# A change to a kernel

A Trainium2 kernel in Tile for eight cores. Each change is traced through the code before it is run; then its result is given, and at the end why.

## The inputs

From the reference program:

~~~python
D_MODEL = 1024
BATCH = 1
SEQ = 256
DEPTH = 2
PLE_DIM = 256
FOX_HEADS = 8
FOX_HEAD_DIM = 64
FOX_WIDTH = FOX_HEADS * FOX_HEAD_DIM
Q_BLOCK = 128
POOL_WINDOWS = (2, 4, 8, 16)
POOL_GROUPS = 4
POOL_GROUP_DIM = 128
POOL_WIDTH = POOL_GROUPS * POOL_GROUP_DIM
GDN_HEADS = 4
GDN_HEAD_DIM = 128
GDN_WIDTH = GDN_HEADS * GDN_HEAD_DIM
GDN_CONV = 4
GDN_CHUNK = 64
N_BRANCHES = 3
IN_SPLITS = (3 * FOX_WIDTH, FOX_HEADS, POOL_WIDTH, 3 * GDN_WIDTH, GDN_HEADS, GDN_HEADS, GDN_WIDTH, N_BRANCHES * D_MODEL)
IN_WIDTH = sum(IN_SPLITS)
PEER_HEADS = 8
PEER_KEYS = 128
PEER_N_EXPERTS = PEER_KEYS * PEER_KEYS
PEER_QUERY_DIM = 256
PEER_HALF = PEER_QUERY_DIM // 2
PEER_TOPK = 16
PEER_TOKEN_BLOCK = 128
DEEPNORM_ALPHA = (2 * DEPTH) ** 0.25
DEEPNORM_BETA = (8 * DEPTH) ** -0.25
LN_EPS = 1e-5
RMS_EPS = 1e-6
L2_EPS = 1e-6
kernel_name = "hybrid_fox_pool_gdn_peer_deepnorm"
~~~

The reference program's inputs, by name, type and shape, before any split over the cores:

~~~text
x: bfloat16 [1, 256, 1024]
p: bfloat16 [2, 1, 256, 256]
w_in: bfloat16 [2, 1024, 7184]
fox_fb: bfloat16 [2, 8]
pool_w: bfloat16 [2, 4, 128, 128]
pool_scale: bfloat16 [2, 512]
gdn_conv: bfloat16 [2, 4, 1, 1536]
gdn_a_log: bfloat16 [2, 4]
gdn_dt_bias: bfloat16 [2, 4]
gdn_norm: bfloat16 [2, 128]
w_branch: bfloat16 [2, 3, 512, 1024]
w_out: bfloat16 [2, 1024, 1024]
ln1_g: bfloat16 [2, 1024]
ln1_b: bfloat16 [2, 1024]
peer_wq: bfloat16 [2, 1024, 2048]
peer_k1: bfloat16 [2, 8, 128, 128]
peer_k2: bfloat16 [2, 8, 128, 128]
peer_u: bfloat16 [2, 16384, 1024]
peer_v: bfloat16 [2, 16384, 1024]
ple_gate: bfloat16 [2, 1024, 1024]
ple_proj: bfloat16 [2, 256, 1024]
ln2_g: bfloat16 [2, 1024]
ln2_b: bfloat16 [2, 1024]
~~~

## The kernel

This version passes the check below. Parts that the changes do not touch are left out, as marked.

~~~python
from contextlib import ExitStack
import ml_dtypes
import numpy as np
import concourse.bass as bass
from concourse import mybir
BF = mybir.dt.bfloat16
F32 = mybir.dt.float32
U32 = mybir.dt.uint32
A = mybir.AluOpType
AF = mybir.ActivationFunctionType
AXX = mybir.AxisListType.X
ALL = ("core_a", "core_b", "hbm")
PAIR = ("core_a", "core_b")
GROUPS = [list(range(8))]
NL = 2
ALPHA = 4 ** 0.25
NEG = -1e30
def input_shard_spec():
    return {
        "fox_fb": (None, ALL),
        "pool_w": (None, PAIR, None, "hbm"),
        "pool_scale": (None, ALL),
# ... lines 23 to 66 left out
def kernel(tc, ins, outs):
    nc = tc.nc
    V, S, G, T, SP = nc.vector, nc.scalar, nc.gpsimd, nc.tensor, nc.sync
# ... lines 70 to 74 left out
    with ExitStack() as es:
# ... lines 76 to 85 left out
        def sb(shape, dt, name, pool=None, **k):
            return (pool or ap_).tile(shape, dt, name=name, tag=k.pop("tag", name), **k)
        def ps(shape, dt=F32, tag="p"):
            return psum[tag].tile(shape, dt, name="ps_" + tag, tag=tag)
        def exchange(dst, src, **pat):
            with tc.collective(replica_groups=GROUPS, shared_outs=[dst], sems=1) as cc:
                (recv,) = cc.sems
                inc = cc.remote_dma_broadcast_einops(dst, src, remote_sem=recv, **pat)
                cc.wait_inc(recv, inc, acquire=[dst])
        bulk = []
        gate = []
        def load(dst, src, pace=4):
            ins_ = SP.dma_start(out=dst, in_=src)
            ins_ = getattr(ins_, "ins", ins_)
            info = mybir.DependencyInfo(mybir.DependencyClass.Sync, mybir.DependencyReason.DATA)
            if gate:
                tc.add_manual_dep(ins_, gate[-1].name, info, reason="start of a bulk load")
            if len(bulk) >= pace:
                tc.add_manual_dep(ins_, bulk[-pace].name, info, reason="pace of bulk loads")
            bulk.append(ins_)
# ... lines 106 to 108 left out
        def preload(func):
            S.activation(junk[:], half1[:], func)
        def warm(n, tag="t"):
            p = ps([128, 512], tag=tag)
            for _ in range(n):
                T.matmul(p[:], lhsT=wz[:, 0:128], rhs=wz[:], start=True, stop=True)
        AG = dict(repeat="R p f -> S p R f")
        A2A = dict(rearrange="R p S f -> S p R f")
        pid = SP.partition_id()
        h = pid // 2
        xn = sb([128, 2, 1024], BF, "xn", tag="d4")
        for b in range(2):
            SP.dma_start(out=xn[:, b, :], in_=ins["x"][0, b * 128 : b * 128 + 128, :])
        mats = sb([128, 11, 128], BF, "mats", cst)
        S.dma_start(out=mats[:, 0:4, :], in_=mats_d[:, 0:4, :])
        ident, fmask, dmask, tri = (mats[:, i, :] for i in range(4))
        rest0 = us0 = None
        prs = sb([128, 3, NL], BF, "prs", cst)
        prow = sb([24, 128], BF, "prow", cst)
        prowb = sb([12, 128], BF, "prowb", cst)
        G.memset(prowb[:], 0.0)
        w_in = ins["w_in"]
        def load_w_in(l):
            def cols(dst, c0, n):
                load(dst, w_in[l, :, bass.ds(c0, n)].rearrange("(k p) c -> p k c", p=128), 2 if l else 6)
            wfba = sb([128, 8, 3], BF, f"wfba{l}", wp)
            wg = sb([128, 8, 448], BF, f"wg{l}", wp, tag="wg")
            wf = sb([128, 8, 192], BF, f"wf{l}", wp, tag="wf")
            wpl = sb([128, 8, 128], BF, f"wpl{l}", wp, tag="wpl")
            wgt = sb([128, 8, 384], BF, f"wgt{l}", wp, tag="wgt")
            cols(wfba[:, :, 2:3], h + 3596, 1)
            cols(wfba[:, :, 1:2], h + 3592, 1)
            cols(wg[:, :, 0:128], h * 128 + 2568, 128)
            cols(wfba[:, :, 0:1], pid + 1536, 1)
            if l == 0:
                cv = ins["gdn_conv"]
                def cvrow(dst, c0, n):
                    SP.dma_start(out=dst, in_=cv[:, :, 0, bass.ds(c0, n)].rearrange("l j c -> (l j) c"))
                cvrow(prow[0:8, :], h * 128 + 512, 128)
                cvrow(prow[8:16, :], h * 128, 128)
                cvrow(prow[16:24, 0:64], pid * 64 + 1024, 64)
                cvrow(prow[16:24, 64:128], h * 128 - (pid % 2) * 64 + 1088, 64)
                for i, n in enumerate(("fox_fb", "gdn_a_log", "gdn_dt_bias")):
                    S.dma_start(out=prs[:, i, :], in_=ins[n][:, 0:1].rearrange("l o -> o l").partition_broadcast(128))
            cols(wg[:, :, 128:256], h * 128 + 2056, 128)
            cols(wg[:, :, 256:320], pid * 64 + 3080, 64)
            cols(wg[:, :, 320:384], h * 256 - pid * 64 + 3144, 64)
            if l == 0:
                SP.dma_start(out=mats[:, 4:11, :], in_=mats_d[:, 4:11, :])
                for i, n in enumerate(("ln1_g", "ln1_b", "ln2_g", "ln2_b")):
                    SP.dma_start(out=prowb[2 * i : 2 * i + 2, :], in_=ins[n][:, :])
                SP.dma_start(out=prowb[8:10, 0:64], in_=ins["gdn_norm"][:, :])
                SP.dma_start(out=prowb[10:12, 64:128], in_=ins["pool_scale"][:, :])
            for i in range(3):
                cols(wf[:, :, i * 64 : i * 64 + 64], pid * 64 + 512 * i, 64)
            cols(wg[:, :, 384:448], pid * 64 + 3600, 64)
            cols(wpl[:], h * 128 + 1544, 128)
            for i in range(3):
                cols(wgt[:, :, i * 128 : i * 128 + 128], pid * 128 + 4112 + 1024 * i, 128)
            return wfba, wg, wf, wpl, wgt
        w0 = load_w_in(0)
        xo = sb([128, 2, 128], BF, "xo")
        SP.dma_start(out=xo[:], in_=ins["x"][0, :, bass.ds(pid * 128, 128)].rearrange("(b p) c -> p b c", p=128))
        band = sb([128, 2, 256], BF, "band", cst)
        SP.dma_start(out=band[:], in_=band_d[bass.ds((pid // 2) * 256, 256), :].rearrange("(b p) c -> p b c", p=128))
        icnt = sb([128, 256], F32, "icnt", cst)
        SP.dma_start(out=icnt[64:128, :], in_=icnt_d[bass.ds((pid // 2) * 64, 64), :])
        lnr = sb([128, NL, 4, 128], BF, "lnr", cst)
        onesb = sb([128, 1], BF, "onesb", cst)
        V.memset(onesb[:], 1.0)
# ... lines 179 to 182 left out
        identf = sb([128, 128], F32, "identf", cst)
        V.tensor_copy(identf[:], ident)
        nhalf = sb([128, 2], F32, "nhalf", cst)
        G.memset(nhalf[:], -0.5)
        phalf = sb([128, 2], F32, "phalf", cst)
        G.memset(phalf[:], 0.5)
        warm(6)
        hT = sb([128, 8, 256], BF, "hT", tag="hT0")
        for i in range(2):
            p = ps([128, 4, 2, 128], BF, "t")
            for k in range(4):
                for b in range(2):
                    T.transpose(p[:, k, b, :], xn[:, b, (4 * i + k) * 128 : (4 * i + k + 1) * 128], ident)
            (S.copy if i else V.tensor_copy)(hT[:, 4 * i : 4 * i + 4, :], p[:].rearrange("p k b c -> p k (b c)"))
        psc = sb([128, NL, 3], F32, "psc", cst)
        V.tensor_copy(psc[:], prs[:].rearrange("p i l -> p l i"))
        nfb = sb([128, NL], F32, "nfb", cst)
        V.tensor_scalar(nfb[:], psc[:, :, 0], -1.0, None, op0=A.mult)
        nea = sb([128, NL], F32, "nea", cst)
        S.activation(nea[:], psc[:, :, 1], AF.Exp)
        preload(AF.Softplus)
        V.tensor_scalar(nea[:], nea[:], -1.0, None, op0=A.mult)
        prm = sb([128, 24], F32, "prm", cst)
        pprm = ps([128, 24], BF, "g")
        T.transpose(pprm[:], prow[:], ident[0:24, 0:24])
        V.tensor_copy(prm[:], pprm[:])
        def make_diag(l, eng):
            dg = sb([128, 12, 128], BF, "dg")
            eng.tensor_tensor(
                dg[:].rearrange("p (c j) f -> p c j f", c=3),
                ident.unsqueeze(1).unsqueeze(1).to_broadcast([128, 3, 4, 128]),
                prm[:].rearrange("p (c l j) -> p l c j", c=3, l=2)[:, l].unsqueeze(3).to_broadcast([128, 3, 4, 128]),
                op=A.mult,
            )
            return dg
        dg = make_diag(0, G)
        ah = sb([128, 2, 128], F32, "ah0")
        iorep = sb([128, 128, 16], BF, "iorep", cst)
        G.iota(iorep[:], [[1, 128], [0, 16]], base=0, channel_multiplier=0, allow_small_or_imprecise_dtypes=True)
        prmb = sb([128, 12], F32, "prmb", cst)
        zn = sb([128, NL], F32, "zn", cst)
        def late_setup():
            pprm = ps([128, 12], BF, "t")
            T.transpose(pprm[:], prowb[:], ident[0:12, 0:12])
            V.tensor_copy(prmb[:], pprm[:])
            V.tensor_scalar(zn[:], prmb[:, 8:10], 0.5, None, op0=A.mult)
            V.tensor_scalar(ah[:], xo[:], ALPHA, None, op0=A.mult)
        def load_rest_a(l):
            w = {}
            w["wbA"] = sb([128, 8, 128], BF, f"wbA{l}", wp, tag="wbA")
            w["wbB"] = sb([64, 8, 128], BF, f"wbB{l}", wp, tag="wbB")
            wb = ins["w_branch"]
            for n in range(3):
                dst = w["wbB"][:] if n == 2 else w["wbA"][n * 64 : n * 64 + 64]
                load(dst, wb[l, n].rearrange("(r p) c -> p r c", p=64))
            w["wpw"] = sb([128, 64], BF, f"wpw{l}", wp, tag="wpw")
            load(w["wpw"][:], ins["pool_w"][l, 0])
            w["kk"] = sb([128, 2, 128], BF, f"kk{l}", wp, tag="kk")
            load(w["kk"][:, 0], ins["peer_k1"][l, 0])
            load(w["kk"][:, 1], ins["peer_k2"][l, 0])
            w["plp"] = sb([128, 2, 128], BF, f"plp{l}", wp, tag="plp")
            load(w["plp"][:], ins["ple_proj"][l].rearrange("(k p) c -> p k c", p=128))
            w["pin"] = sb([128, 2, 256], BF, f"pin{l}", wp, tag="pin")
            load(w["pin"][:], ins["p"][l, 0].rearrange("(b p) c -> p b c", p=128))
            w["wo"] = sb([128, 8, 128], BF, f"wo{l}", wp, tag="wo")
            load(w["wo"][:], ins["w_out"][l].rearrange("(k p) c -> p k c", p=128))
            return w
        def load_rest_b(l, w):
            w["wq"] = sb([128, 8, 256], BF, f"wq{l}", wp, tag="wq")
            load(w["wq"][:], ins["peer_wq"][l].rearrange("(k p) c -> p k c", p=128))
            w["plg"] = sb([128, 8, 128], BF, f"plg{l}", wp, tag="plg")
            load(w["plg"][:], ins["ple_gate"][l].rearrange("(k p) c -> p k c", p=128))
            return w
        def load_u(l):
            us = []
            for j in range(16):
                u = sb([128, 1024], BF, f"u{l}_{j}", sp_, tag="v")
                load(u[:], ins["peer_u"][l, j * 128 : (j + 1) * 128, :], 3)
                us.append(u)
            return us
        def load_v(l):
            vs = []
            for j in range(16):
                v = sb([128, 1024], BF, f"v{l}_{j}", sp_, tag="v")
                load(v[:], ins["peer_v"][l, j * 128 : (j + 1) * 128, :])
                vs.append(v)
            return vs
        def small(name, n=2, dt=F32):
            return sb([128, n], dt, name)
        def blk(b):
            return slice(b * 128, b * 128 + 128)
        def project(hT, wts):
            wfba, wg, wf, wpl, wgt = wts
            E = {
                "xp": sb([128, 3, 260], BF, "xp"),
                "fqk": sb([64, 2, 256], BF, "fqk"),
                "fv": sb([128, 2, 64], BF, "fv"),
                "xg": sb([128, 2, 128], BF, "xg"),
            }
            G.memset(E["xp"][:, :, 0:3], 0.0)
            def k_(i, lo, hi, tag="p"):
                p = ps([128, 256], tag=tag)
                for k in range(8):
                    T.matmul(p[:, lo:hi], lhsT=wg[:, k, 128 * i : 128 * i + 128], rhs=hT[:, k, lo:hi], start=k == 0, stop=k == 7)
                return lambda: V.tensor_copy(E["xp"][:, i, 3 + lo : 3 + hi], p[:, lo:hi])
            def fqk_(lo, hi):
                p = ps([64, 2, 256])
                for i in range(2):
                    for k in range(8):
                        T.matmul(p[:, i, lo:hi], lhsT=wf[:, k, i * 64 : i * 64 + 64], rhs=hT[:, k, lo:hi], start=k == 0, stop=k == 7)
                        if hi - lo > 128 and k == 3:
                            yield
                    if i == 0:
                        yield
                yield
                S.copy(E["fqk"][:, :, lo:hi], p[:, :, lo:hi])
            def fv_(bs):
                p = ps([128, 2, 64])
                for b in bs:
                    for k in range(8):
                        T.matmul(p[:, b, :], lhsT=hT[:, k, blk(b)], rhs=wf[:, k, 128:192], start=k == 0, stop=k == 7)
                return lambda: V.tensor_copy(E["fv"][:, bs[0] :, :] if bs[-1] else E["fv"][:, 0:1, :], p[:, bs[0] : bs[-1] + 1, :])
            def xg_(bs):
                p = ps([128, 2, 128])
                for b in bs:
                    for k in range(8):
                        T.matmul(p[:, b, :], lhsT=hT[:, k, blk(b)], rhs=wpl[:, k, :], start=k == 0, stop=k == 7)
                    if b == 0 and len(bs) > 1:
                        yield
                yield
                V.tensor_copy(E["xg"][:, bs[0] : bs[-1] + 1, :], p[:, bs[0] : bs[-1] + 1, :])
            E.update(k=k_, fqk_=fqk_, fv_=fv_, xg_=xg_)
            return E
        def early(E):
            for i in range(3):
                E["k"](i, 0, 128)()
            yield
            for _ in E["fqk_"](0, 128):
                pass
            E["fv_"]((0,))()
            for _ in E["xg_"]((0,)):
                pass
        def mixer(l, hT, ah, wts, dg, rest, E):
            wfba, wg, wf, wpl, wgt = wts
            L = {"rest": rest, "us": us0}
            lo = 128 if l else 0
            bs = (1,) if l else (0, 1)
            def proj(dst, w, c0, n, ks=range(8)):
                for k in ks:
                    T.matmul(dst, lhsT=w[:, k, c0 : c0 + n], rhs=hT[:, k, :], start=k == 0, stop=k == 7)
            def fill_gen():
                c = E["k"](2, lo, 256)
                yield
                c()
                yield from E["fqk_"](lo, 256)
                pcv = ps([128, 256])
                for j in range(4):
                    T.matmul(pcv[:], lhsT=dg[:, 8 + j, :], rhs=xp[:, 2, j : j + 256], start=j == 0, stop=j == 3)
                yield
                thv = sb([128, 256], F32, "thv")
                S.activation(thv[:], pcv[:], AF.Tanh, scale=0.5)
                fvc = E["fv_"](bs)
                yield
                V.scalar_tensor_tensor(vT[:], thv[:], 1.0, pcv[:], op0=A.add, op1=A.mult)
                fvc()
                pS = ps([128, 3, 128], F32, "t")
                T.matmul(pS[:, 0, :], lhsT=fqk[:, 0, blk(0)], rhs=fqk[:, 1, blk(0)], start=True, stop=False)
                T.matmul(pS[:, 0, :], lhsT=ident, rhs=fmask, start=False, stop=False)
                gcol(pS[:, 0, :], 0, tri, 0, stop=True)
                T.matmul(pS[:, 1, :], lhsT=fqk[:, 0, blk(1)], rhs=fqk[:, 1, blk(0)], start=True, stop=False)
                gcol(pS[:, 1, :], 0, tri, 0, stop=True)
                yield
                T.matmul(pS[:, 2, :], lhsT=fqk[:, 0, blk(1)], rhs=fqk[:, 1, blk(1)], start=True, stop=False)
                T.matmul(pS[:, 2, :], lhsT=ident, rhs=fmask, start=False, stop=False)
                gcol(pS[:, 2, :], 0, ones[:], 0)
                gcol(pS[:, 2, :], 0, tri, 1, stop=True)
# ... lines 359 to 374 left out
                pz = ps([64, 256])
                proj(pz[:], wg, 384, 64, range(4))
                yield
                V.reciprocal(fs[:], fs[:])
                prn = sb([128, 3, 128], BF, "prn")
                V.tensor_scalar(prn[:, 0, :], pr[:, 0, :], fs[:, 0:1], None, op0=A.mult)
                V.tensor_scalar(prn[:, 1:3, :], pr[:, 1:3, :], fs[:, 1:2], None, op0=A.mult)
                proj(pz[:], wg, 384, 64, range(4, 8))
                yield
                thz = sb([64, 256], F32, "thz")
# ... lines 385 to 388 left out
                pP = ps([128, 3, 128], BF, "t")
                for i in range(3):
                    T.transpose(pP[:, i, :], prn[:, i, :], ident)
                yield
                V.scalar_tensor_tensor(zg[:], thz[:], 1.0, pz[:], op0=A.add, op1=A.mult)
                pool = sb([128, 256], BF, "pool")
                S.copy(pool[:], ppo[:])
                pTt = sb([128, 3, 128], BF, "pTt")
                V.tensor_copy(pTt[:], pP[:])
                if l == 0:
                    late_setup()
                G.tensor_scalar(zg[:], zg[:], zn[0:64, l : l + 1], None, op0=A.mult)
                for n in range(3):
                    pg = ps([128, 256])
                    proj(pg[:], wgt, n * 128, 128, range(4))
                    yield
                    if n == 0:
                        pl1 = sb([128, 256], BF, "pl1")
                        pO = ps([64, 256], tag="t")
                        T.matmul(pO[:, 0:128], lhsT=fv[:, 0, :], rhs=pTt[:, 0, :], start=True, stop=True)
                        T.matmul(pO[:, 128:256], lhsT=fv[:, 0, :], rhs=pTt[:, 1, :], start=True, stop=False)
                        T.matmul(pO[:, 128:256], lhsT=fv[:, 1, :], rhs=pTt[:, 2, :], start=False, stop=True)
                        pmx = ps([128, 256], tag="t")
                        T.matmul(pmx[64:128, :], lhsT=L["rest"]["wpw"][:], rhs=pool[:], start=True, stop=True)
                        yield
                        S.copy(pl1[0:64, :], pO[:])
                        V.scalar_tensor_tensor(pl1[64:128, :], pmx[64:128, :], prmb[64:128, 10 + l : 11 + l], icnt[64:128, :], op0=A.mult, op1=A.mult)
                        L["ag1"] = sb([128, 8, 256], BF, "ag1", tag="a4")
# ... lines 417 to 420 left out
                    L["gates"] = n
                L["uts"] = []
                pg = prep_peer(l, L["rest"], L)
                for j in range(16):
                    if j == 0:
                        next(pg, None)
                        yield
                    if j == 3:
                        next(pg, None)
                    L["ut"](L["act_only"] or j % 2 == 0)
                    yield
            def ut_step(on_act, defer=False):
                j = len(L["uts"])
                ut = sb([128, 8, 128], BF, f"ut{l}_{j}", up, tag="ut")
                p = ps([128, 8, 128], BF, "t")
                for k in range(8):
                    T.transpose(p[:, k, :], L["us"][j][:, k * 128 : (k + 1) * 128], ident)
                L["uts"].append(ut)
                ev = lambda: (S.copy if on_act else V.tensor_copy)(ut[:], p[:])
                return ev if defer else ev()
            L["ut"] = ut_step
            L["act_only"] = False
            fg = fill_gen()
            def fill(n):
                for _ in range(n):
                    if next(fg, "end") == "end":
                        break
            vT = sb([128, 256], BF, "vT")
            fqk, fv, xg, xp = E["fqk"], E["fv"], E["xg"], E["xp"]
            r = sb([128, 2, 128], BF, "rv")
            zg = sb([64, 256], F32, "zg")
            thg = sb([128, 3, 256], F32, "thg")
            if l == 0:
                warm(5)
            pf = ps([128, 2, 3], tag="g")
            for b in range(2):
                for k in range(8):
                    T.matmul(pf[:, b, :], lhsT=hT[:, k, blk(b)], rhs=wfba[:, k, :], start=k == 0, stop=k == 7)
            X = sb([128, 2, 2], F32, "spx")
            V.tensor_scalar(X[:, 1, :], pf[:, :, 2], psc[:, l, 2:3], None, op0=A.add)
# ... lines 461 to 474 left out
            if l:
                gate.append(getattr(xc, "ins", xc))
                L["us"] = load_u(l)
                load_rest_b(l, L["rest"])
            def gcol(dst, kind, mat, b, start=False, stop=False):
                for i in range(2):
                    T.matmul(dst, lhsT=ghl[:, i, kind, b : b + 1].to_broadcast([128, 128]), rhs=mat, start=start and i == 0, stop=stop and i == 1)
# ... lines 482 to 485 left out
            def conv_mm(i):
                pc = ps([128, 256], tag="g")
                for j in range(4):
                    T.matmul(pc[:], lhsT=dg[:, 4 * i + j, :], rhs=xp[:, i, j : j + 256], start=j == 0, stop=j == 3)
                return pc
            def conv_act(i, pc):
                th = sb([128, 256], F32, f"thk{i}")
                S.activation(th[:], pc[:], AF.Tanh, scale=0.5)
                V.scalar_tensor_tensor(kq[:, i, :], th[:], 1.0, pc[:], op0=A.add, op1=A.mult)
# ... lines 495 to 533 left out
            BT = sb([128, 7, 2, 128], BF, "BT", tag="d4")
# ... lines 535 to 608 left out
            on = sb([128, 2, 64], BF, "on")
# ... lines 610 to 613 left out
            for b in range(2):
                T.transpose(pon[:, blk(b)], on[:, b, :], ident)
            pl2 = sb([64, 256], BF, "pl2")
            V.tensor_tensor(pl2[:], pon[:], zg[:], op=A.mult)
            ag2 = sb([64, 8, 256], BF, "ag2", tag="c4")
            exchange(ag2[:], pl2[:], **AG)
            while "ag1" not in L:
                fill(1)
            def branch(w, a, lo, hi):
                p = ps([128, 256], tag="g")
                for R in range(8):
                    T.matmul(p[:], lhsT=w[lo:hi, R, :], rhs=a[lo:hi, R, :], start=R == 0, stop=R == 7)
                return p
            while L.get("gates", -1) < 1:
                fill(1)
            m0 = sb([128, 256], F32, "m0")
            m1 = sb([128, 256], F32, "m1")
            p = branch(rest["wbA"], L["ag1"], 0, 64)
            V.scalar_tensor_tensor(m0[:], thg[:, 0, :], 1.0, p[:], op0=A.add, op1=A.mult)
            p = branch(rest["wbA"], L["ag1"], 64, 128)
            V.scalar_tensor_tensor(m1[:], thg[:, 1, :], 1.0, p[:], op0=A.add, op1=A.mult)
            V.tensor_tensor(m0[:], m0[:], m1[:], op=A.add)
            while L.get("gates", -1) < 2:
                fill(1)
            while len(L["uts"]) < 2:
                fill(1)
            p = branch(rest["wbB"], ag2, 0, 64)
            m2 = sb([128, 256], F32, "m2", tag="thv")
            V.scalar_tensor_tensor(m2[:], thg[:, 2, :], 1.0, p[:], op0=A.add, op1=A.mult)
            mg = sb([128, 256], BF, "mg")
            V.tensor_tensor(mg[:], m0[:], m2[:], op=A.add)
            mT = sb([128, 8, 256], BF, "mT", tag="b4")
            exchange(mT[:], mg[:], **AG)
            fill(4)
            y = sb([128, 2, 128], F32, "y")
            for b in range(2):
                p = ps([128, 128], tag="g")
                for k in range(8):
                    T.matmul(p[:], lhsT=mT[:, k, blk(b)], rhs=rest["wo"][:, k, :], start=k == 0, stop=k == 7)
                V.scalar_tensor_tensor(y[:, b, :], p[:], 0.5, ah[:, b, :], op0=A.mult, op1=A.add)
            L["fill"] = fill
            return y, L
        def ln_core(l, which, y, bs, gap):
            n = len(bs)
            b0 = bs[0]
            st = sb([128, 2, 6], F32, f"lnst{b0}")
            for i, b in enumerate(bs):
                V.bn_stats(st[:, i, :], y[:, b, :])
            sta = sb([128, 8, 12], F32, f"lnsta{b0}")
            exchange(sta[:, :, 0 : 6 * n], st[:, 0:n].rearrange("p a b -> p (a b)"), **AG)
            gap()
            mv = sb([128, 2, 2], F32, f"lnmv{b0}")
            for i in range(n):
                V.bn_aggr(mv[:, i, :], sta[:, :, 6 * i : 6 * i + 6])
            rstd = small(f"lnrstd{b0}")
            V.tensor_scalar(rstd[:, 0:n], mv[:, 0:n, 1], 1e-5, None, op0=A.add)
            G.tensor_tensor(rstd[:, 0:n], rstd[:, 0:n], nhalf[:, 0:n], op=A.pow)
            xh = sb([128, 2, 128], F32, f"xh{b0}")
            for i, b in enumerate(bs):
                V.tensor_scalar(xh[:, i, :], y[:, b, :], mv[:, i, 0:1], rstd[:, i : i + 1], op0=A.subtract, op1=A.mult)
            return xh
        def ln_rows(l, which, n):
            return [lnr[:, l, 2 * which + i, :].unsqueeze(1).to_broadcast([128, n, 128]) for i in range(2)]
        def ln_T(l, which, xh, n):
            p = [ps([128, 128], tag="g") for _ in range(n)]
            for i in range(n):
                T.transpose(p[i][:], xh[:, i, :], identf[:])
            c = which * 4 + l
            return p, prmb[:, c : c + 1], prmb[:, c + 2 : c + 3]
        def ln1(l, y, L):
            def gap():
                L["act_only"] = True
                L["fill"](3)
                warm(2, "p")
                L["act_only"] = False
            xh = ln_core(l, 0, y, (0, 1), gap)
            fill = L["fill"]
            p, g, b_ = ln_T(l, 0, xh, 2)
            hT = sb([128, 8, 256], BF, "hT", tag="hT1")
            hL = sb([128, 8, 256], BF, "hL", tag="a4")
            hls = []
            for b in range(2):
                hl = sb([128, 2, 128], BF, f"hl{b}", tag=("pl1", "hl1")[b])
                hx = sb([128, 128], F32, f"hx{b}", tag=("m1", "zg")[b])
                S.activation(hl[:, 0], p[b][:], AF.Identity, scale=g, bias=b_)
                V.tensor_scalar(hx[:], p[b][:], g, b_, op0=A.mult, op1=A.add)
                V.tensor_tensor(hl[:, 1], hx[:], hl[:, 0], op=A.subtract)
                hls.append(hl)
            dst = [(hL if c else hT)[:, :, 128 * b : 128 * b + 128] for b in range(2) for c in range(2)]
            with tc.collective(replica_groups=GROUPS, shared_outs=dst, sems=4) as cc:
                sems = cc.sems
                incs = [cc.remote_dma_broadcast_einops(dst[i], hls[i // 2][:, i % 2, :], remote_sem=sems[i], **AG) for i in range(4)]
                for i in range(4):
                    cc.wait_inc(sems[i], incs[i], acquire=[dst[i]])
            fill(2)
            warm(1, "p")
            ah = sb([128, 2, 128], F32, "ah", tag="ah1")
            rows = ln_rows(l, 0, 2)
            G.tensor_tensor(ah[:], xh[:], rows[0], op=A.mult)
            G.tensor_tensor(ah[:], ah[:], rows[1], op=A.add)
            return hT, ah, hL
        def ln2_block(l, y, b, last, hT, ah):
            xh = ln_core(l, 1, y, (b,), lambda: None)
            yield
            rows = ln_rows(l, 1, 1)
            if last:
                hf = sb([128, 128], F32, f"hf32{b}")
                V.tensor_tensor(hf[:], xh[:, 0], lnr[:, l, 2, :], op=A.mult)
                hb = sb([128, 128], BF, f"hb{b}")
                V.tensor_tensor(hb[:], hf[:], lnr[:, l, 3, :], op=A.add)
                fin = sb([128, 8, 128], BF, f"fin{b}", tag=f"fr{b}")
                exchange(fin[:], hb[:], **AG)
                SP.dma_start(out=out[0, b * 128 : b * 128 + 128, :], in_=fin[:].rearrange("p r c -> p (r c)"))
                return
            p, g, bb = ln_T(l, 1, xh, 1)
            ho = sb([128, 128], BF, f"ho2{b}")
            S.activation(ho[:], p[0][:], AF.Identity, scale=g, bias=bb)
            if b:
                preload(AF.Softplus)
            exchange(hT[:, :, b * 128 : b * 128 + 128], ho[:], **AG)
            G.tensor_tensor(ah[:, b, :], xh[:, 0], lnr[:, l, 2, :], op=A.mult)
            G.tensor_tensor(ah[:, b, :], ah[:, b, :], lnr[:, l, 3, :], op=A.add)
            G.tensor_scalar(ah[:, b, :], ah[:, b, :], ALPHA, None, op0=A.mult)
        def prep_peer(l, rest, L):
            kT = sb([128, 2, 128], BF, "kT")
# ... lines 739 to 756 left out
        def peer(l, hT, hL, ah, L):
# ... lines 758 to 763 left out
            def ple():
                ppg = ps([128, 2, 128])
                for b in range(2):
                    for k in range(8):
                        T.matmul(ppg[:, b, :], lhsT=hT[:, k, b * 128 : b * 128 + 128], rhs=rest["plg"][:, k, :], start=k == 0, stop=k == 7)
                    yield
                S.activation(thp[:], ppg[:], AF.Tanh, scale=0.5)
            def act_gen():
                late = []
                def flush():
                    while late:
                        late.pop(0)()
# ... lines 776 to 793 left out
            clk = {"v": 0.0, "p": 0.0}
            def pe_to(t):
                while clk["p"] < t:
                    if next(ag, 0) == 0:
                        break
                    clk["p"] += 0.66
# ... lines 800 to 802 left out
            def topk(b):
# ... lines 804 to 860 left out
                V.tensor_tensor(
                    eq[:],
                    kf[:].unsqueeze(2).to_broadcast([128, 2, 16, 16]),
                    iorep[:, 0:16, :].unsqueeze(1).to_broadcast([128, 2, 16, 16]),
                    op=A.is_equal,
                )
# ... lines 867 to 869 left out
                R3 = sb([128, 3, 16], BF, f"R3{b}")
                V.tensor_scalar(wt[:], th[:], 1.0, None, op0=A.add)
                V.tensor_scalar(th[:], th[:], -1.0, 1.0, op0=A.mult, op1=A.add)
                V.reciprocal(th[:], th[:])
                yield 0.1
                with nc.allow_low_precision(reason="one nonzero term per sum"):
                    V.tensor_reduce(R3[:, 0:2, :], eq[:].rearrange("p a m c -> p a c m"), axis=AXX, op=A.add)
                yield 0.6
                V.tensor_tensor(wt[:], wt[:], th[:], op=A.mult)
                pe_to(clk["v"] + 0.6)
                pr3 = ps([16, 3, 128], BF, "t")
                for f in range(2):
                    T.transpose(pr3[:, f, :], R3[:, f, :], ident)
                V.tensor_reduce(wsum[:], wt[:], axis=AXX, op=A.add)
                yield 0.1
                V.reciprocal(wsum[:], wsum[:])
                yield 0.1
                V.tensor_scalar(R3[:, 2, :], wt[:], wsum[:], None, op0=A.mult)
                yield 0.1
                pe_to(clk["v"] + 0.4)
                T.transpose(pr3[:, 2, :], R3[:, 2, :], ident)
                d3s[f"src{b}"] = 1
                yield 0.0
                d3s.pop(f"src{b}")
                src3 = sb([16, 8, 3, 16], BF, f"src3{b}")
                V.tensor_copy(src3[:], pr3[:].rearrange("p f (s t) -> p s f t", s=8))
# ... lines 896 to 900 left out
            def onehots(b):
                def bc(f):
                    return d3s[b][:, f, :].unsqueeze(1).to_broadcast([128, 128, 16])
                O2 = sb([128, 128, 16], BF, "O2", tag="a4")
                V.tensor_tensor(O2[:], iorep[:], bc(1), op=A.is_equal)
                yield 1.2
                O1 = sb([128, 128, 16], BF, "O1", tag="b4")
                V.tensor_tensor(O1[:], iorep[:], bc(0), op=A.is_equal)
                OO[b] = O2, O1
                yield 1.2
                V.tensor_tensor(O1[:], O1[:], bc(2), op=A.mult)
                yield 1.2
            def build_w(b):
                O2, O1 = OO[b]
                Ws = sb([128, 8, 16, 16], BF, f"Ws{b}", tag=("d4", "Ws1")[b])
                for q in range(4):
                    p = ps([128, 4, 128], tag="g")
                    for t in range(4):
                        T.matmul(p[:, t, :], lhsT=O2[:, :, 4 * q + t], rhs=O1[:, :, 4 * q + t], start=True, stop=True)
                    dst = Ws[:].rearrange("p s i t -> p t (s i)")[:, 4 * q : 4 * q + 4, :]
                    (V.tensor_copy if b and q % 2 else S.copy)(dst, p[:])
                wr = sb([128, 8, 256], BF, f"Wr{b}", tag=("c4", "Wr1")[b])
                exchange(wr[:], Ws[:].rearrange("p s i t -> p s (i t)"), **A2A)
                Wr[b] = wr
            def gate_mul(b, qs=range(4)):
                gb = gact[:, :, b * 128 : b * 128 + 128].rearrange("p j (r t) -> p j r t", t=16)
                wb = Wr[b][:].rearrange("p r (j t) -> p j r t", t=16)
                for q in qs:
                    V.tensor_tensor(gb[:, 4 * q : 4 * q + 4], gb[:, 4 * q : 4 * q + 4], wb[:, 4 * q : 4 * q + 4], op=A.mult)
            def ple_base():
                V.scalar_tensor_tensor(base[:], thp[:], 1.0, pj[:], op0=A.add, op1=A.mult)
                V.scalar_tensor_tensor(base[:], ah[:], ALPHA, base[:], op0=A.mult, op1=A.add)
            last = [None]
            def step(g):
                d = next(g, None)
                if d is None:
                    return False
                clk["v"] += d + (0.12 if last[0] is g else 0.02)
                last[0] = g
                pe_to(clk["v"])
                return True
            def router(b):
                pq = ps([128, 2, 128], tag="g")
                for i in range(2):
                    for c in range(2):
                        for k in range(8):
                            T.matmul(pq[:, i, :], lhsT=rest["wq"][:, k, i * 128 : i * 128 + 128], rhs=(hL if c else hT)[:, k, b * 128 : b * 128 + 128], start=c == 0 and k == 0, stop=c == 1 and k == 7)
                qT = sb([128, 2, 128], BF, f"qT{b}")
                qL = sb([128, 2, 128], BF, f"qL{b}")
                while b and clk["v"] < 2.3 and step(tk[0]):
                    pass
                qc = S.copy(qT[:], pq[:])
                V.tensor_tensor(qL[:], pq[:], qT[:], op=A.subtract)
                if b == 0:
                    gate.append(getattr(qc, "ins", qc))
                    st_["vs"] = load_v(l)
                    if l < NL - 1:
                        st_["nxt"] = (load_w_in(l + 1), make_diag(l + 1, G), load_rest_a(l + 1))
                else:
                    clk["v"] += 0.4
                    for _ in range(2):
                        next(ag)
                pc = ps([128, 2, 128], tag="t")
                for i in range(2):
                    T.matmul(pc[:, i, :], lhsT=qT[:, i, :], rhs=kT[:, i, :], start=True, stop=False)
                    T.matmul(pc[:, i, :], lhsT=qL[:, i, :], rhs=kT[:, i, :], start=False, stop=True)
                psc_.append(pc)
            tk = [topk(0), topk(1)]
            router(0)
            clk["v"], clk["p"] = 0.0, 9.9
            router(1)
            clk["p"] = 3.4
            vs, nxt = st_["vs"], st_.get("nxt")
            n1 = 0
            def side(n):
                nonlocal n1
                while n1 < n and step(tk[1]):
                    n1 += 1
            n = 0
            while step(tk[0]):
                n += 1
                if n % 3 == 0:
                    side(n // 3)
                if "src0" in d3s:
                    side(n1 + 3)
            side(15)
            oh = onehots(0)
            while step(oh):
                pass
            clk["v"] += 0.6
            pe_to(clk["v"])
            clk["v"] -= 0.6
            build_w(0)
            clk["p"] += 1.2
            while step(tk[1]):
                pass
            pe_to(99.0)
            gate_mul(0, range(3))
            for _ in onehots(1):
                pass
            gate_mul(0, (3,))
# ... lines 1002 to 1004 left out
            if l < NL - 1:
                nhT = sb([128, 8, 256], BF, "hT", tag="hT0")
                nah = sb([128, 2, 128], F32, "ah", tag="ah0")
            def finish(b):
                p = ps([128, 128], tag="g")
                for R in range(8):
                    T.matmul(p[:], lhsT=ident, rhs=frs[b][:, R, :], start=R == 0, stop=R == 7)
                V.tensor_tensor(y[:, b, :], base[:, b, :], p[:], op=A.add)
                yield from ln2_block(l, y, b, l == NL - 1, nhT, nah)
            fin0 = finish(0)
            for b in range(2):
                fo = sb([128, 8, 128], BF, f"fo{b}", tag=("thg", "e2")[b])
                pv = [ps([128, 512], tag="pt"[b]) for _ in range(2)]
                for j in range(16):
                    if b == 0 and j == 4:
                        build_w(1)
                    if b and j == 6:
                        next(fin0, None)
                    if b and j == 13:
                        next(fin0, None)
                    for hf in range(2):
                        T.matmul(pv[hf][:], lhsT=gact[:, j, b * 128 : b * 128 + 128], rhs=vs[j][:, hf * 512 : hf * 512 + 512], start=j == 0, stop=j == 15)
                if b == 0:
                    gate_mul(1, range(2))
                for hf in range(2):
                    (S.copy if hf else V.tensor_copy)(fo[:].rearrange("p s c -> p (s c)")[:, hf * 512 : hf * 512 + 512], pv[hf][:])
                fr = sb([128, 8, 128], BF, f"fr{b}")
                exchange(fr[:], fo[:], **A2A)
# ... lines 1033 to 1036 left out
            if l < NL - 1:
                E = project(nhT, nxt[0])
                er = early(E)
                next(er)
            for _ in finish(1):
                if l < NL - 1:
                    for _ in er:
                        pass
                    warm(1)
            if l < NL - 1:
                warm(6)
                nxt = nxt + (E,)
            return nhT, nah, nxt
        rest0 = load_rest_a(0)
        load_rest_b(0, rest0)
        us0 = load_u(0)
        for i, n in enumerate(("ln1_g", "ln1_b", "ln2_g", "ln2_b")):
            SP.dma_start(out=lnr[:, :, i, :], in_=ins[n][:, :].partition_broadcast(128))
        with tc.manual_schedule(engines={mybir.EngineType.PE, mybir.EngineType.DVE, mybir.EngineType.Activation}):
            nxt = (w0, dg, rest0, project(hT, w0))
            for l in range(NL):
                y, L = mixer(l, hT, ah, *nxt)
                hT, ah, hL = ln1(l, y, L)
                hT, ah, nxt = peer(l, hT, hL, ah, L)
~~~

## The check

Each version is built for the chip and then run in the instruction-level simulator with its race detector on. The run must end, and the outputs must be finite and agree with the reference within bounds. A version can fail by a data race, a semaphore race, a deadlock, NaN or inf, wrong values, a read of memory that it has not written, or a refusal by the build. The simulator fills memory that was never written with NaN and refuses most reads of bytes that still belong to an earlier tile. Tile gives a tile its slot at its first write; tiles of one tag take their slots in the order in which the code first writes them, while other ready work may be reordered; a deadlock over slots is found when the kernel is built.

## Change 1, to the kernel above

~~~diff
--- before.py
+++ after.py
@@ -138,7 +138,6 @@
             wgt = sb([128, 8, 384], BF, f"wgt{l}", wp, tag="wgt")
             cols(wfba[:, :, 2:3], h + 3596, 1)
             cols(wfba[:, :, 1:2], h + 3592, 1)
-            cols(wg[:, :, 0:128], h * 128 + 2568, 128)
             cols(wfba[:, :, 0:1], pid + 1536, 1)
             if l == 0:
                 cv = ins["gdn_conv"]
@@ -150,6 +149,7 @@
                 cvrow(prow[16:24, 64:128], h * 128 - (pid % 2) * 64 + 1088, 64)
                 for i, n in enumerate(("fox_fb", "gdn_a_log", "gdn_dt_bias")):
                     S.dma_start(out=prs[:, i, :], in_=ins[n][:, 0:1].rearrange("l o -> o l").partition_broadcast(128))
+            cols(wg[:, :, 0:128], h * 128 + 2568, 128)
             cols(wg[:, :, 128:256], h * 128 + 2056, 128)
             cols(wg[:, :, 256:320], pid * 64 + 3080, 64)
             cols(wg[:, :, 320:384], h * 256 - pid * 64 + 3144, 64)
@@ -193,7 +193,9 @@
             for k in range(4):
                 for b in range(2):
                     T.transpose(p[:, k, b, :], xn[:, b, (4 * i + k) * 128 : (4 * i + k + 1) * 128], ident)
-            (S.copy if i else V.tensor_copy)(hT[:, 4 * i : 4 * i + 4, :], p[:].rearrange("p k b c -> p k (b c)"))
+            for n, eng in ((2, V.tensor_copy), (2, S.copy)) if i else ((4, V.tensor_copy),):
+                o = 4 - n if eng is S.copy else 0
+                eng(hT[:, 4 * i + o : 4 * i + o + n, :], p[:, o : o + n].rearrange("p k b c -> p k (b c)"))
         psc = sb([128, NL, 3], F32, "psc", cst)
         V.tensor_copy(psc[:], prs[:].rearrange("p i l -> p l i"))
         nfb = sb([128, NL], F32, "nfb", cst)
@@ -206,16 +208,17 @@
         pprm = ps([128, 24], BF, "g")
         T.transpose(pprm[:], prow[:], ident[0:24, 0:24])
         V.tensor_copy(prm[:], pprm[:])
-        def make_diag(l, eng):
+        def make_diag(l, first):
             dg = sb([128, 12, 128], BF, "dg")
-            eng.tensor_tensor(
-                dg[:].rearrange("p (c j) f -> p c j f", c=3),
-                ident.unsqueeze(1).unsqueeze(1).to_broadcast([128, 3, 4, 128]),
-                prm[:].rearrange("p (c l j) -> p l c j", c=3, l=2)[:, l].unsqueeze(3).to_broadcast([128, 3, 4, 128]),
-                op=A.mult,
-            )
+            for c, eng in enumerate((first, G, G)):
+                eng.tensor_tensor(
+                    dg[:, 4 * c : 4 * c + 4, :],
+                    ident.unsqueeze(1).to_broadcast([128, 4, 128]),
+                    prm[:, 8 * c + 4 * l : 8 * c + 4 * l + 4].unsqueeze(2).to_broadcast([128, 4, 128]),
+                    op=A.mult,
+                )
             return dg
-        dg = make_diag(0, G)
+        dg = make_diag(0, V)
         ah = sb([128, 2, 128], F32, "ah0")
         iorep = sb([128, 128, 16], BF, "iorep", cst)
         G.iota(iorep[:], [[1, 128], [0, 16]], base=0, channel_multiplier=0, allow_small_or_imprecise_dtypes=True)
@@ -226,7 +229,6 @@
             T.transpose(pprm[:], prowb[:], ident[0:12, 0:12])
             V.tensor_copy(prmb[:], pprm[:])
             V.tensor_scalar(zn[:], prmb[:, 8:10], 0.5, None, op0=A.mult)
-            V.tensor_scalar(ah[:], xo[:], ALPHA, None, op0=A.mult)
         def load_rest_a(l):
             w = {}
             w["wbA"] = sb([128, 8, 128], BF, f"wbA{l}", wp, tag="wbA")
@@ -257,7 +259,7 @@
             us = []
             for j in range(16):
                 u = sb([128, 1024], BF, f"u{l}_{j}", sp_, tag="v")
-                load(u[:], ins["peer_u"][l, j * 128 : (j + 1) * 128, :], 3)
+                load(u[:], ins["peer_u"][l, j * 128 : (j + 1) * 128, :], 2)
                 us.append(u)
             return us
         def load_v(l):
@@ -334,6 +336,8 @@
                 c = E["k"](2, lo, 256)
                 yield
                 c()
+                if l == 0:
+                    late_setup()
                 yield from E["fqk_"](lo, 256)
                 pcv = ps([128, 256])
                 for j in range(4):
@@ -395,8 +399,6 @@
                 S.copy(pool[:], ppo[:])
                 pTt = sb([128, 3, 128], BF, "pTt")
                 V.tensor_copy(pTt[:], pP[:])
-                if l == 0:
-                    late_setup()
                 G.tensor_scalar(zg[:], zg[:], zn[0:64, l : l + 1], None, op0=A.mult)
                 for n in range(3):
                     pg = ps([128, 256])
@@ -427,19 +429,19 @@
                         yield
                     if j == 3:
                         next(pg, None)
-                    L["ut"](L["act_only"] or j % 2 == 0)
+                    L["ut"](L["eng"].pop(0) if L["eng"] else j % 2 == 0)
                     yield
             def ut_step(on_act, defer=False):
                 j = len(L["uts"])
                 ut = sb([128, 8, 128], BF, f"ut{l}_{j}", up, tag="ut")
-                p = ps([128, 8, 128], BF, "t")
+                p = ps([128, 8, 128], BF, "t" if defer or j % 2 else "p")
                 for k in range(8):
                     T.transpose(p[:, k, :], L["us"][j][:, k * 128 : (k + 1) * 128], ident)
                 L["uts"].append(ut)
                 ev = lambda: (S.copy if on_act else V.tensor_copy)(ut[:], p[:])
                 return ev if defer else ev()
             L["ut"] = ut_step
-            L["act_only"] = False
+            L["eng"] = []
             fg = fill_gen()
             def fill(n):
                 for _ in range(n):
@@ -635,8 +637,6 @@
             V.tensor_tensor(m0[:], m0[:], m1[:], op=A.add)
             while L.get("gates", -1) < 2:
                 fill(1)
-            while len(L["uts"]) < 2:
-                fill(1)
             p = branch(rest["wbB"], ag2, 0, 64)
             m2 = sb([128, 256], F32, "m2", tag="thv")
             V.scalar_tensor_tensor(m2[:], thg[:, 2, :], 1.0, p[:], op0=A.add, op1=A.mult)
@@ -644,7 +644,9 @@
             V.tensor_tensor(mg[:], m0[:], m2[:], op=A.add)
             mT = sb([128, 8, 256], BF, "mT", tag="b4")
             exchange(mT[:], mg[:], **AG)
-            fill(4)
+            if l == 0:
+                V.tensor_scalar(ah[:], xo[:], ALPHA, None, op0=A.mult)
+            fill(6)
             y = sb([128, 2, 128], F32, "y")
             for b in range(2):
                 p = ps([128, 128], tag="g")
@@ -661,13 +663,14 @@
                 V.bn_stats(st[:, i, :], y[:, b, :])
             sta = sb([128, 8, 12], F32, f"lnsta{b0}")
             exchange(sta[:, :, 0 : 6 * n], st[:, 0:n].rearrange("p a b -> p (a b)"), **AG)
-            gap()
+            gap(0)
             mv = sb([128, 2, 2], F32, f"lnmv{b0}")
             for i in range(n):
                 V.bn_aggr(mv[:, i, :], sta[:, :, 6 * i : 6 * i + 6])
             rstd = small(f"lnrstd{b0}")
             V.tensor_scalar(rstd[:, 0:n], mv[:, 0:n, 1], 1e-5, None, op0=A.add)
             G.tensor_tensor(rstd[:, 0:n], rstd[:, 0:n], nhalf[:, 0:n], op=A.pow)
+            gap(1)
             xh = sb([128, 2, 128], F32, f"xh{b0}")
             for i, b in enumerate(bs):
                 V.tensor_scalar(xh[:, i, :], y[:, b, :], mv[:, i, 0:1], rstd[:, i : i + 1], op0=A.subtract, op1=A.mult)
@@ -681,11 +684,12 @@
             c = which * 4 + l
             return p, prmb[:, c : c + 1], prmb[:, c + 2 : c + 3]
         def ln1(l, y, L):
-            def gap():
-                L["act_only"] = True
-                L["fill"](3)
-                warm(2, "p")
-                L["act_only"] = False
+            def gap(n):
+                L["eng"] = [0, 1, 1] if n == 0 else [0, 1]
+                for _ in range(len(L["eng"])):
+                    L["fill"](1)
+                if n:
+                    warm(1, "p")
             xh = ln_core(l, 0, y, (0, 1), gap)
             fill = L["fill"]
             p, g, b_ = ln_T(l, 0, xh, 2)
@@ -705,15 +709,15 @@
                 incs = [cc.remote_dma_broadcast_einops(dst[i], hls[i // 2][:, i % 2, :], remote_sem=sems[i], **AG) for i in range(4)]
                 for i in range(4):
                     cc.wait_inc(sems[i], incs[i], acquire=[dst[i]])
-            fill(2)
-            warm(1, "p")
+            L["eng"] = [1, 0, 1]
+            fill(3)
             ah = sb([128, 2, 128], F32, "ah", tag="ah1")
             rows = ln_rows(l, 0, 2)
             G.tensor_tensor(ah[:], xh[:], rows[0], op=A.mult)
             G.tensor_tensor(ah[:], ah[:], rows[1], op=A.add)
             return hT, ah, hL
         def ln2_block(l, y, b, last, hT, ah):
-            xh = ln_core(l, 1, y, (b,), lambda: None)
+            xh = ln_core(l, 1, y, (b,), lambda n: None)
             yield
             rows = ln_rows(l, 1, 1)
             if last:
@@ -876,7 +880,7 @@
                     V.tensor_reduce(R3[:, 0:2, :], eq[:].rearrange("p a m c -> p a c m"), axis=AXX, op=A.add)
                 yield 0.6
                 V.tensor_tensor(wt[:], wt[:], th[:], op=A.mult)
-                pe_to(clk["v"] + 0.6)
+                pe_to(clk["v"] + (1.6 if b else 0.6))
                 pr3 = ps([16, 3, 128], BF, "t")
                 for f in range(2):
                     T.transpose(pr3[:, f, :], R3[:, f, :], ident)
@@ -960,7 +964,7 @@
                     clk["v"] += 0.4
                     for _ in range(2):
                         next(ag)
-                pc = ps([128, 2, 128], tag="t")
+                pc = ps([128, 2, 128], tag="g")
                 for i in range(2):
                     T.matmul(pc[:, i, :], lhsT=qT[:, i, :], rhs=kT[:, i, :], start=True, stop=False)
                     T.matmul(pc[:, i, :], lhsT=qL[:, i, :], rhs=kT[:, i, :], start=False, stop=True)
@@ -987,9 +991,9 @@
             oh = onehots(0)
             while step(oh):
                 pass
-            clk["v"] += 0.6
-            pe_to(clk["v"])
-            clk["v"] -= 0.6
+            pe_to(clk["v"] + 0.6)
+            for _ in range(3):
+                clk["v"] += next(tk[1])
             build_w(0)
             clk["p"] += 1.2
             while step(tk[1]):
@@ -1014,7 +1018,7 @@
             fin0 = finish(0)
             for b in range(2):
                 fo = sb([128, 8, 128], BF, f"fo{b}", tag=("thg", "e2")[b])
-                pv = [ps([128, 512], tag="pt"[b]) for _ in range(2)]
+                pv = [ps([128, 512], tag="tp"[b]) for _ in range(2)]
                 for j in range(16):
                     if b == 0 and j == 4:
                         build_w(1)
@@ -1051,7 +1055,7 @@
         load_rest_b(0, rest0)
         us0 = load_u(0)
         for i, n in enumerate(("ln1_g", "ln1_b", "ln2_g", "ln2_b")):
-            SP.dma_start(out=lnr[:, :, i, :], in_=ins[n][:, :].partition_broadcast(128))
+            load(lnr[:, :, i, :], ins[n][:, :].partition_broadcast(128))
         with tc.manual_schedule(engines={mybir.EngineType.PE, mybir.EngineType.DVE, mybir.EngineType.Activation}):
             nxt = (w0, dg, rest0, project(hT, w0))
             for l in range(NL):
~~~

### Trace

**Step 1. The hunks in order.**
- `load_w_in`: the load of `wg[:, :, 0:128]` moves behind the `prow` and `prs` loads.
- Setup of `hT`: the second half is split over V and S with an offset `o`.
- `make_diag`: one instruction becomes three over `dg[:, 4c:4c+4]`, the first on V for layer 0.
- `late_setup`: loses the `ah` write and is called earlier; `pprm` stays in PSUM tag "t".
- `load_u`: pace 3 becomes 2.
- `ut_step`: even steps that are not deferred use tag "p"; their engine, and that of the odd ones, comes from the list `L["eng"]` while it holds entries, else from `j % 2 == 0`.
- The loop until two `uts` exist is removed; `fill(4)` becomes `fill(6)`; `ah` is written after the `mT` exchange.
- `ln_core`: `gap` is called twice; `ln1` and `ln2_block` are adapted.
- `topk`: the `pe_to` budget for b=1 grows.
- `router`: `pc` moves from tag "t" to "g".
- After `onehots(0)`: three bare `next(tk[1])`.
- `pv`: tags are swapped, "tp"[b].
- `lnr` is loaded through `load`.

**Step 2. The `wg` load.** Same source columns, `h * 128 + 2568`, and same destination `wg[:, :, 0:128]`. Its readers are the matmuls of `k_(0, ...)`, traced behind all of `load_w_in`, so Tile sees the write first. Only the pacing neighbours change.

**Step 3. The split copy of `hT`.** The lines:

`for n, eng in ((2, V.tensor_copy), (2, S.copy)) if i else ((4, V.tensor_copy),):`
`o = 4 - n if eng is S.copy else 0`
`eng(hT[:, 4 * i + o : 4 * i + o + n, :], p[:, o : o + n]...)`

Trip i=0: one pair, n=4. `eng` is a V method, so o=0, and `hT[:, 0:4]` gets `p[:, 0:4]`. Shapes agree at [128, 4, 256].

Trip i=1, first pair: n=2, `eng` a V method, o=0. `hT[:, 4:6]` gets `p[:, 0:2]`.

Trip i=1, second pair: n=2, `eng` holds the object that `S.copy` gave when the tuple was built. Is the test `eng is S.copy` true? The right side is a second attribute lookup on `S`. A method looked up through an instance gives a fresh bound-method object at each lookup. The first object is still alive in `eng`, so the second cannot be that object either. `==` would compare the function and the instance; `is` compares object identity and yields False. Hence o=0 again, and the intended 4 - 2 = 2 is not taken.

The S copy therefore writes `hT[:, 4:6]` from `p[:, 0:2]` once more: the same values over the same bytes, which Tile orders as a write after a write. No instruction writes `hT[:, 6:8]`.

**Step 4. Does anything else write `hT[:, 6:8]` before a read?** The tile is `sb([128, 8, 256], BF, "hT", tag="hT0")`, made just above, with these copies as its only printed writers. The next tile of tag "hT0" is `nhT` in `peer(0)`, a different tile and later. `ln1` writes a tile of tag "hT1". No memset or DMA targets this `hT`.

Readers in layer 0: `pf` in `mixer` loops `for k in range(8)` with `lhsT=hT[:, k, blk(b)]`. k=0..3 reads trip i=0, k=4..5 reads trip i=1, and k=6 reads columns that no one wrote. `k_`, `fqk_`, `fv_`, `xg_` and `proj` also run to k=7. The simulator holds NaN in unwritten memory, and a read there counts as an unwritten read. This happens at the first k=6 matmul, on every schedule. The finding would vanish only if `S.copy` returned one cached object, and no printed line caches it.

**Step 5. `make_diag`.** `prm` was viewed as "(c l j)" with l=2 and j=4, so column 8c + 4l + j. The new slice `8 * c + 4 * l : +4` agrees: c=0, l=0 gives 0:4; c=1, l=1 gives 12:16; c=2, l=1 gives 20:24. Operands are SBUF, legal for V and G. `dg` gets its 12 rows from three disjoint writes, closed by `dg[:, 4 * c : 4 * c + 4, :]`.

**Step 6. `late_setup` and `ah`.** `zn` and `prmb` are now written before the `zg` scaling and before `pl1` reads `prmb`; `prowb` is filled by DMAs traced earlier. `ah` is written for l=0 just before `y` reads `ah[:, b, :]`; the parameter of `mixer` is the outer `ah` there. Tile places the semaphores.

**Step 7. `uts` and the engine list.** Does `L["uts"]` exist when filling goes on? `L["gates"] = 2` is followed in the same step by `L["uts"] = []` and the first `next(pg, None)`. `fill(6)` makes steps j=0..5, with the second `next(pg)` at j=3. The gaps make 6, 7, 8 and then 9, 10; `fill(3)` makes 11, 12, 13. That is 14 of 16, and the rest falls to `act_gen`, partly left out. Each list is exactly as long as its fills, so `pop(0)` empties it.

**Step 8. PSUM tags and `next(tk[1])`.** A [128, 8, 128] BF tile is 2 KiB per partition, one bank, under "p" as under "t". `pc` in "g" is read by `topk`, whose reads are left out, as are the bufs of the pools. For b=1, `while b and clk["v"] < 2.3 and step(tk[0])` runs part of `topk(0)` before `pc` is written. Whether a slot cycle exists cannot be decided from the printed lines. The three `next` calls need three yields left in `tk[1]`; its length is partly hidden too. `pv` keeps two tiles per b.

**Step 9. `lnr` through `load`.** The four loads follow the 16 `u` loads as before on SP. The added edges point to earlier loads in `bulk`, so they add no backward edge. The readers in `ln1` come later.

**Step 10. Weighing.** The slot questions of step 8 are possible at most. Step 4 is certain on every schedule and is met in the first matmuls of layer 0: `hT[:, 6:8]` is read without a writer. NaN on the way would follow from it, but the read itself comes first. The forecast is a read of memory that was never written.

Verdict before the run: it reads memory that it has not written, or goes out of bounds (chance of passing: 10 in 100).

### Result

The version read memory that it had not written, or went out of bounds.

~~~text
concourse.bass_interp.WorkerFailure: Worker process crashed during simulation: 1 (exit code 1), 2 (exit code 1), 3 (exit code 1), 4 (exit code 1), 5 (exit code 1), 6 (exit code 1), 7 (exit code 1), 8 (exit code 1)
Worker 1 raised RuntimeError: Attempt to read data for sbuf tensor hT_192 (id: 28) accessed memory that's uninitialized
(The other workers' errors are in this exception's `raised`, and on stderr.)
~~~

## Trying a fix

Steps 3 and 4 found this fault: the message's `hT_192` is the setup tile `hT`, whose columns 6:8 stay unwritten because `eng is S.copy` is False and `o` stays 0. A repair has to give the ScalarE copy offset 2, which stating the offset in the tuple does without any identity test.

~~~diff
--- before.py
+++ after.py
@@ -194,6 +194,5 @@
                 for b in range(2):
                     T.transpose(p[:, k, b, :], xn[:, b, (4 * i + k) * 128 : (4 * i + k + 1) * 128], ident)
-            for n, eng in ((2, V.tensor_copy), (2, S.copy)) if i else ((4, V.tensor_copy),):
-                o = 4 - n if eng is S.copy else 0
+            for o, n, eng in ((0, 2, V.tensor_copy), (2, 2, S.copy)) if i else ((0, 4, V.tensor_copy),):
                 eng(hT[:, 4 * i + o : 4 * i + o + n, :], p[:, o : o + n].rearrange("p k b c -> p k (b c)"))
         psc = sb([128, NL, 3], F32, "psc", cst)
~~~

The three copies now write `hT[:, 0:4]`, `hT[:, 4:6]` and `hT[:, 6:8]`, from `p[:, 0:4]`, `p[:, 0:2]` and `p[:, 2:4]`, so every k has a writer. No space or semaphore is added. The build had already succeeded, so the slot cycle that step 8 left open did not occur. What remains is a later fault that the early stop hid, perhaps in the router or the interleaving of `tk[1]`; that is less likely than a pass. Chance of passing: 87 in 100.

The patched version passed the check.

The pass confirms that the missing offset was the fault and, by the completed build, that no slot cycle arises; it was not run on a chip. The patch cures the fault: every slice of `hT` gets a writer. It adds no order beyond that and gives up no part of the change. No other printed line compares methods by identity; `last[0] is g` compares the stored generator object with the one in hand, and no attribute lookup makes a new one, so it is sound.

## Why change 1 failed

The deciding rule is Python's: each lookup of a method through an instance gives a new bound-method object, so `is` between two lookups is False. The checker's refusal of unwritten bytes exposes it. Before the change, each trip wrote `hT[:, 4 * i : 4 * i + 4, :]` in one copy, and no offset hung on a test.

By the code, a chip would sum whatever SBUF held in a quarter of the transposed input.

The trace in hindsight. The forecast was right. Step 3 decided it with the identity test, and step 4 followed the missing writer to the k=6 matmuls. Recounted, of the eight slices along k: 4 from i=0, 2 from i=1 written twice, 2 unwritten. In step 7 the `uts` number 6 after `fill(6)`, 9 and 11 after the two gaps, and 14 of 16 after `fill(3)`.

Step 8 left slot cycles and the three `next(tk[1])` open because lines are left out; the patched version settles both by passing, since the repair does not touch them. Step 4's clause on a cached `S.copy` is settled by the message and the repair.

To carry over. When one copy of a tile is split over engines and the offset depends on which engine method is in hand, evaluate the comparison itself: `is` between two lookups of a method is False, so check that the written ranges still cover the tile.
